# A change to a kernel

A Trainium2 kernel in raw Bass. Each change is traced through the code before it is run; then its result is given, and at the end why.

## The inputs

From the reference program:

~~~python
D_MODEL = 1024
BATCH = 1
SEQ = 512
DEPTH = 1
CHUNK = 64
SG_BLOCK = 128
A_WIDTH = 1024
A_GROUPS = 8
A_GROUP_DIM = A_WIDTH // A_GROUPS
B_WIDTH = 1024
B_GROUPS = 8
CONV_WIDTH = 3
D_FF = 4 * D_MODEL
N_BRANCHES = 2
EPS = 1e-6
IN_COLS = 2 * A_WIDTH + 3 * B_WIDTH + N_BRANCHES * D_MODEL
Q_BLOCK = 128
SB_HEAD_DIM = 64
SB_HEADS = (D_MODEL // 2) // SB_HEAD_DIM
SB_WIDTH = SB_HEADS * SB_HEAD_DIM
GLA_HEADS = 4
GLA_DV = (D_MODEL // 2) // GLA_HEADS
GLA_DK = GLA_DV // 2
GLA_VWIDTH = GLA_HEADS * GLA_DV
GLA_KWIDTH = GLA_HEADS * GLA_DK
GLA_GATE_RANK = 16
GLA_TAU = 16.0
MIX_WIDTH = SB_WIDTH + GLA_VWIDTH
D_FF_2 = 2816
N_MOD = 6
IN_SPLITS = (SB_WIDTH, SB_WIDTH, SB_WIDTH,
             GLA_KWIDTH, GLA_KWIDTH, GLA_VWIDTH,
             GLA_VWIDTH, GLA_GATE_RANK)
IN_WIDTH = sum(IN_SPLITS)
_drawn_inputs = setup_inputs
def setup_inputs(seed=0):
    out = dict(first_inputs(seed))
    for name, value in second_inputs(seed + 1).items():
        if name != "x":
            out[name + "_2"] = value
    return out
def setup_inputs(seed=0):
    import zlib
    import numpy as np
    out = dict(_drawn_inputs(seed))
    spreads = {}
    factors = {'b_gate': 8.0,
     'g_norm1_2': 2.686,
     'g_gla_out_2': 6.492,
     'g_norm2_2': 3.897,
     'b_conv_2': 8.0,
     'g_final_2': 2.878}
    for name, (base, spread) in spreads.items():
        noise = np.random.default_rng([zlib.crc32(name.encode()), seed]).standard_normal(out[name].shape)
        drawn = base * np.exp(spread * noise) if base else spread * noise
        out[name] = __import__('jax').numpy.asarray(drawn.astype(out[name].dtype))
    for name, factor in factors.items():
        out[name] = (out[name] * factor).astype(out[name].dtype)
    return out
~~~

## The kernel

This version passes the check below. Parts that the changes do not touch are left out, as marked.

~~~python
from contextlib import ExitStack
import concourse.bass as bass
from concourse import mybir
P = 128
S = 512
D = 1024
KT = D // P
HALF = KT // 2
HALF_S = S // 2
UNIT = 256
NBLK = S // P
EPS = 1e-6
F2 = 2816
SB_HEADS, SB_DIM = 8, 64
GLA_HEADS, DK, DV, CHUNK = 4, 64, 128, 64
NCH = S // CHUNK
RANK = 16
TAU = 16.0
NMOD = 6
F32 = mybir.dt.float32
F32R = mybir.dt.float32r
BF16 = mybir.dt.bfloat16
# ... lines 23 to 29 stand in the diff
NQ = sum(n for _, n in QUADS)
OPERANDS = [("x0", 8), ("n1", 8), ("u", 8), ("bg", 8), ("pb", 8), ("n2", 8), ("ff", 32), ("n3", 8), ("gla", 4),
            ("n4", 16), ("mlp", 16), ("last", 6)]
# ... lines 33 to 39 stand in the diff
C_NMIX, C_BGATE, C_NV, C_CONV, C_NFF, C_C, C_NFIN = 0, 8, 24, 32, 56, 64, 72
# ... lines 41 to 46 stand in the diff
HEADS_AT_ONCE = 2
PARTS = 4
ITEMS = [[(2, 0), (3, 2 * P)], [(1, 0)], [(0, 0)]]
N_ITEMS = len(ITEMS) * SB_HEADS // HEADS_AT_ONCE
TILE_KINDS = [("v", 4), ("q", 2), ("k", 2), ("gk", 2), ("gv", 4), ("q", 2), ("k", 2), ("gq", 2), ("gg", 4)]
MIX_TILES = []
# ... lines 53 to 66 left out
        for part, kind in ((0, "o"), (3, "turn_o")):
# ... lines 68 to 74 left out
    order += [("part", (4, 0, 6)), ("turn_v", 3), ("part", (4, 6, KT)), ("fg", 0), ("tile", 5), ("fg", 1), ("tile", 6), ("fg", 2), ("decayed", 0),
              ("tile", 7)]
    shaped, split = [], []
    for t in range(8, 24):
        for part in range(PARTS):
# ... lines 80 to 103 left out
def vector_order():
    def ends_tile(event):
        return event[0] == "tile" or (event[0] == "part" and event[1][2] == KT)
    order, held, late = [], None, []
    for event in MIXER:
        if event[0] in ("tile", "part"):
            if held is not None:
                order += [held] + late
            held, late = None, []
            if ends_tile(event):
                held = event
        elif held is None or event[0] in ("turn_v", "turn_k", "turn_gv", "turn_o", "z", "lo") or event in (("fg", 1), ("fg", 2)):
# ... lines 116 to 122 left out
    pair, kind = m // len(ITEMS), m % len(ITEMS)
    blocks = [(i, P * i, S - P * i, c0) for i, c0 in ITEMS[kind]]
    return pair, kind, blocks, sum(width for _, _, width, _ in blocks)
def build(nc, a, out):
    ctx = ExitStack()
    with ctx:
        def sb(name, cols, dt=F32, parts=P):
            return ctx.enter_context(nc.sbuf_tensor(name, [parts, cols], dt))
        def sem(name):
            return ctx.enter_context(nc.semaphore(name))
        scratch = ExitStack()
        under_hi0 = scratch.enter_context(nc.sbuf_tensor("under_hi0", [P, KT * S], F32))
# ... lines 135 to 154 stand in the diff
        mod = sb("modulation", NMOD * KT)
        scales = sb("mod_scales", 4 * KT)
        cvec = sb("c_silu", KT)
        ssum = sb("square_sums", S)
        spread = sb("inverse_rms_diagonals", S)
        rms = sb("rms_by_token", 2 * NBLK)
        tA = [sb(f"value{j}", S) for j in range(2)]
        tB = sb("evacuated", 2 * S)
        acc = sb("ada_sums", ADA)
        stat = sb("v_stats", 3 * NBLK)
# ... lines 165 to 167 left out
        ident = sb("identity", P)
# ... lines 169 to 173 left out
        before = sb("key_before_query", P)
        epsc = sb("eps", 1)
        def banks(name, n):
            return ctx.enter_context(nc.psum_tensor(name, [P, n * S], F32))[:, :]
        ps = [banks(f"bank{k}", 1) for k in range(2)]
        two_banks, two_aux = banks("bank23", 2), banks("aux01", 2)
        ps += [two_banks[:, k * S:(k + 1) * S] for k in range(2)]
        aux = [two_aux[:, k * S:(k + 1) * S] for k in range(2)] + [banks(f"aux{k}", 1) for k in (2, 3)]
# ... lines 182 to 199 left out
        gv_tok = kept[:, 4 * S:8 * S]
        vec_rows = shared[:, 0:4 * P]
        ws_rows = kept[:, 1024:2048]
        ssum3 = yb[:, 2 * S:3 * S]
        one = ones[:, 0:1]
        sq3 = [yb[:, S:2 * S], yb[:, 3 * S:4 * S]]
        scaled = [tA[0][:, :], tA[1][:, :], gk[0], gk[1]]
        mean_w, eps_sq = (columns2[:, n:n + 1] for n in range(2))
        def tb(j):
# ... lines 209 to 214 stand in the diff
            return table[:, bass.ds(c, n)]
        gain_loaded, vec_loaded, late_loaded, ws_loaded, small_loaded = (
            sem(n) for n in ("gain_loaded", "vec_loaded", "late_loaded", "ws_loaded", "small_loaded"))
        x_loaded = [sem(f"x_loaded{c}") for c in range(4)]
        consts, masks_begun = sem("consts"), sem("masks_begun")
        rows_turned, table_kept, ws_turned, ws_kept, x_turned, x_kept, act_kept = (
            sem(n) for n in ("rows_turned", "table_kept", "ws_turned", "ws_kept", "x_turned", "x_kept", "act_kept"))
        first_landed, first_hi, first_lo = sem("first_landed"), sem("first_hi"), sem("first_lo")
        c_ready, gain2_done = sem("c_ready"), sem("gain2_done")
        x_sumsq, v_gelu = sem("x_sumsq"), sem("v_gelu")
        raw_landed = [sem(f"raw_landed{j}") for j in range(2)]
        w_hi_done, w_lo_done, tile_done = sem("w_hi_done"), sem("w_lo_done"), sem("tile_done")
        bank_read = [sem(f"bank_read{k}") for k in range(4)]
        value, act_hi, operand = sem("value"), sem("act_hi"), sem("operand")
        sq_done, sum_added, sq3_done, sum3_added, norm_summed, rms_done, inv_done, norm_spread = (
            sem(n) for n in ("sq_done", "sum_added", "sq3_done", "sum3_added", "norm_summed", "rms_done", "inv_done",
                             "norm_spread"))
        v_turned, v_kept, v_sumsq, v_rms, v_inv, v_normed = (
            sem(n) for n in ("v_turned", "v_kept", "v_sumsq", "v_rms", "v_inv", "v_normed"))
        mixed, mix_biased, tap0, tap1, tap2 = (sem(n) for n in ("mixed", "mix_biased", "tap0", "tap1", "tap2"))
        ada_landed, ada_step, ada_turned, mod_done = (sem(n) for n in ("ada_landed", "ada_step", "ada_turned", "mod_done"))
        silu_done = sem("silu_done")
        rms_kept = sem("rms_kept")
        aux2_filled, aux2_read = sem("aux2_filled"), sem("aux2_read")
        gf_hi, gf_lo = sem("gf_hi"), sem("gf_lo")
        g_abs, g_exp, g_log, g_sp, g_cum, g_rest, g_dec, k_dec, g_state, o_sq, g_inv, g_scaled = (
            sem(n) for n in ("g_abs", "g_exp", "g_log", "g_sp", "g_cum", "g_rest", "g_dec", "k_dec", "g_state",
                             "o_sq", "g_inv", "g_scaled"))
        o_sum, o_log = sem("o_sum"), sem("o_log")
        reset_ready, gate_done = sem("reset_ready"), sem("gate_done")
        z_done, z_low, z_exp, z_log, sp_raw, sp_done, sp_hi, sp_lo, tri_done, w_exp, w_masked, pv_done, later_done = (
# ... lines 246 to 258 stand in the diff
            return hi0[:, 0:KT * 2 * RANK].rearrange("p (k e n) -> p k e n", e=2, n=RANK)[:, :, part, :]
        def heads(buf, c0, width):
            return buf.rearrange("p (e n) -> p e n", e=HEADS_AT_ONCE)[:, :, c0:c0 + width]
        def diagonals(buf, kind):
            if kind == 0:
                return buf.rearrange("p (e b n) -> p e b n", e=HEADS_AT_ONCE, n=2 * P)[:, :, :, 0:P]
            return heads(buf, 0, P)
        def x_free(d):
            return (act_kept, d // 2) if d >= 2 and d % 2 == 0 else (x_kept, d + 1 if d < 2 else (d + 3) // 2)
# ... lines 268 to 275 stand in the diff
            whole = [m for m in SUM if SUM[m] < SUM[name]]
# ... lines 277 to 282 stand in the diff
        def _(sp):
            xt = a["x"][0].rearrange("(b p) n -> p b n", p=P)
            def load_x(c):
                cs = slice(c * 2 * P, (c + 1) * 2 * P)
                sp.dma_start(gates[:, :].rearrange("p (b n) -> p b n", b=NBLK)[:, :, cs], xt[:, :, cs])\
                  .then_inc(x_loaded[c], 16)
            def unit(q, j, w, row_tile, column, k_tiles=KT):
                if not (isinstance(q, int) and q == 0):
                    sp.wait_ge(w_lo_done, 4 * (q - 1) + 2 * j + 2)
                sp.dma_start(raw[j][:, 0:k_tiles * UNIT].rearrange("p (k n) -> p k n", n=UNIT),
                             rows(w)[:, bass.ds(row_tile, k_tiles), bass.ds(column, UNIT)])\
                  .then_inc(raw_landed[j], 16)
            def columns(q0, w, c0, n=2):
# ... lines 296 to 318 left out
            with sp.Fori(0, 4) as c:
                for part in range(2):
                    with sp.Fori(0, 2) as i:
                        q = F["ff"] + 4 * c + 2 * part + i
                        for j in range(2):
                            if part == 0:
                                unit(q, j, a["w_ff1"][0], 0, D * c + 2 * UNIT * i + UNIT * j)
                            else:
                                unit(q, j, a["w_ff2"][0], KT * c, 2 * UNIT * i + UNIT * j)
            for u, c0 in enumerate(mixer_columns):
                unit(MIX_Q + u // 2, u % 2, a["w_in_2"][0], 0, c0)
            columns(F["out2"], a["w_out_2"][0], 0)
            w_up, w_down = a["w_up_2"][0], a["w_down_2"][0]
            with sp.Fori(0, 2) as c:
                with sp.Fori(0, 4) as i:
                    for j in range(2):
                        unit(F["mlp"] + 6 * c + i, j, w_up, 0, D * c + UNIT * i + F2 * j)
# ... lines 336 to 353 stand in the diff
            pool.memset(neg_tri[:, :].bitcast(F32), -1.0).then_inc(masks_begun, 1)
            pool.memset(before[:, :], 1.0).then_inc(masks_begun, 1)
            pool.wait_ge(masks_begun, 3)
            pool.affine_select(out=ident[:, :], in_=ident[:, :], compare_op=ALU.not_equal, fill=1.0, base=0,
                               pattern=[[-1, P]], channel_multiplier=1).then_inc(consts, 1)
# ... lines 359 to 363 left out
            pool.memset(mean_w, 1.0 / D).then_inc(consts, 1)
            pool.memset(eps_sq, EPS * EPS).then_inc(consts, 1)
            pool.memset(neg_one[:, :].bitcast(F32), -1.0).then_inc(consts, 1)
            pool.memset(epsc[:, :], EPS).then_inc(consts, 1)
# ... lines 368 to 370 left out
            pool.dma_start(mixb[:, :], a["b_s"][0].rearrange("g i -> (g i)").partition_broadcast(P)).then_inc(small_loaded, 16)
            for part in range(2):
                pool.dma_start(wfg[RANK * part:RANK * (part + 1), :], a["w_fg2_2"][0]).then_inc(small_loaded, 16)
            pool.dma_start(raw_gf[:, :].rearrange("p (k n) -> p k n", n=RANK),
                           rows(a["w_in_2"][0])[:, :, 6 * S:6 * S + RANK]).then_inc(small_loaded, 16)
            with pool.Fori(0, 16) as piece:
                pool.wait_ge(ada_step, 1 + KT * piece)
                pool.dma_start(ada_raw.rearrange("p (k n) -> p k n", n=ADA),
                               rows(a["w_ada_2"][0])[:, :, bass.ds(ADA * piece, ADA)]).then_inc(ada_landed, 16)
            for m in range(N_ITEMS):
                pool.wait_ge(w_exp, m + 1)
                e = diagonals(E[m % 3], m % len(ITEMS))
# ... lines 383 to 388 stand in the diff
                last = k_tiles if last is None else last
                if first == 0:
                    for k in tiles:
                        pe.wait_ge(w_lo_done, 4 * q + k + 1)
                        if free is not None:
                            pe.wait_ge(*free)
                        elif not (isinstance(q, int) and q == 0):
                            pe.wait_ge(bank_read[k], q)
                products(q, tiles, op, ready, first, last, k_tiles, bank)
            def products(q, tiles, op, ready, first, last, k_tiles=KT, bank=None):
                a_hi, a_lo = OP[op]
                for kt in range(first, last):
                    if ready is not None:
                        ready(kt)
                    ah, al = a_hi[:, kt * S:(kt + 1) * S], a_lo[:, kt * S:(kt + 1) * S]
                    for k in tiles:
                        wh, wl = w_hi[k][:, kt * P:(kt + 1) * P], w_lo[k][:, kt * P:(kt + 1) * P]
                        dst = ps[k] if bank is None else bank
# ... lines 407 to 415 left out
            def made(base):
                return lambda kt: pe.wait_ge(operand, base + kt + 1)
# ... lines 418 to 438 left out
            def turn(dst, src, signal):
                for b in range(NBLK):
                    mm = pe.transpose(dst[:, b * P:(b + 1) * P], src[:, b * P:(b + 1) * P], ident[:, :])
                mm.then_inc(signal, 1)
            def sum_squares(norm):
                if norm == "between":
                    pe.wait_ge(sum_added, summed(norm, 9))
                    for b in range(NBLK):
                        mm = pe.matmul(aux[0][:, b:b + 1], ssum[:, b * P:(b + 1) * P], mean_w, start=True, stop=True)
                    mm.then_inc(norm_summed, 1)
                    return
                if norm == "n3":
                    pe.wait_ge(sum3_added, 8)
                    sums, last = ssum3, sq3[1]
                else:
                    pe.wait_ge(sum_added, summed(norm, 8))
                    sums, last = ssum[:, :], tb(1)
                for b in range(NBLK):
                    pe.matmul(aux[0][:, b:b + 1], sums[:, b * P:(b + 1) * P], mean_w, start=(b == 0), stop=False,
                              skip_group_check=True)
                if norm == "n3":
                    pe.wait_ge(ada_step, 1 + KT * (NMOD * KT // 3))
                    turn_late_sums(ADA_LATE[0])
                    pe.wait_ge(sq3_done, 8)
                else:
                    pe.wait_ge(sq_done, squared(norm) + 8)
                for b in range(NBLK):
                    mm = pe.matmul(aux[0][:, b:b + 1], last[:, b * P:(b + 1) * P], mean_w, start=False,
                                   stop=(b == NBLK - 1), skip_group_check=True)
                mm.then_inc(norm_summed, 1)
# ... lines 469 to 630 left out
            for event in MIXER:
# ... lines 632 to 680 left out
                elif kind == "tri":
                    pair, which, blocks, width = item(n)
# ... lines 683 to 690 left out
                    for e in range(HEADS_AT_ONCE):
                        if which == 0:
                            for sp in halves:
                                mm = pe.matmul(zb[:, e * S + P:e * S + 2 * P], neg_one[:, :],
                                               sp[:, e * S + 2 * P:e * S + 3 * P], start=False, stop=True,
                                               skip_group_check=True)
                        else:
                            cols = (which + 1) * P
                            mm = pe.matmul(zb[:, e * S + P:e * S + P + cols], neg_one[:, :].bitcast(F32),
                                           later[which][:, e * cols:(e + 1) * cols], start=False, stop=True,
                                           skip_group_check=True)
                    mm.then_inc(tri_done, 1)
                elif kind == "pv":
                    pair, which, blocks, width = item(n)
# ... lines 705 to 726 left out
            def half_products(tiles, op, h, signal, ready=None, first=0, last=KT):
                a_hi, a_lo = OP[op]
                for kt in range(first, last):
                    if ready is not None:
                        ready(kt)
                    columns = slice(kt * S + h * HALF_S, kt * S + (h + 1) * HALF_S)
                    for k in tiles:
                        wh, wl = w_hi[k][:, kt * P:(kt + 1) * P], w_lo[k][:, kt * P:(kt + 1) * P]
                        dst = ps[k][:, tokens(h)]
# ... lines 736 to 779 left out
            for k in (2, 3):
                pe.wait_ge(w_lo_done, 4 * q + k + 1)
                pe.wait_ge(bank_read[k], q)
                half_products((k,), 1, 0, None)
            half_products((0, 1), 1, 1, tile_done, n4_made(1))
            for k in (2, 3):
                half_products((k,), 1, 1, tile_done)
            def mlp_round(c, first):
                with pe.Fori(first, 4) as i:
                    stream_quad(F["mlp"] + 6 * c + i, 1, n4_made(1))
                with pe.Fori(0, 2) as i:
                    stream_quad(F["mlp"] + 6 * c + 4 + i, 0, made(MADE["mlp"] + KT * c))
# ... lines 792 to 813 stand in the diff
                if k % 2 == 0:
                    act.wait_ge(raw_landed[k // 2], 16 * (q + 1))
                if not (isinstance(q, int) and q == 0):
                    act.wait_ge(tile_done, 4 * (q - 1) + k + 1)
                src = raw[k // 2][:, 0:k_tiles * UNIT].rearrange("p (k n) -> p k n", n=UNIT)
                act.activation(w_hi[k][:, 0:k_tiles * P].rearrange("p (k n) -> p k n", n=P),
                               src[:, :, k % 2 * P:(k % 2 + 1) * P], ACT.Copy).then_inc(w_hi_done, 1)
            def round_operand(op, n, src, shift=None):
                if shift is None:
                    act.activation(tile(OP[op][0], n), src, ACT.Copy).then_inc(act_hi, 1)
                else:
                    act.activation(tile(OP[op][0], n), src, ACT.Identity, bias=shift).then_inc(act_hi, 1)
            def square(norm, n, slot):
                act.wait_ge(sum_added, summed(norm, max(n, 1)))
                act.activation(tb(slot), tile(x, n), ACT.Square).then_inc(sq_done, 1)
            def norm(name, op, shift=None, meanwhile=None, preload=True):
                if preload:
                    act.preload_act_table(ACT.Sqrt)
                act.wait_ge(norm_summed, NORM[name])
                act.activation(rms[:, 0:NBLK], aux[0][:, 0:NBLK], ACT.Sqrt,
                               bias=eps_sq if name == "n3" else epsc[:, :]).then_inc(rms_done, 1)
                if meanwhile is not None:
                    meanwhile()
                if op is not None:
                    for n in range(KT):
                        act.wait_ge(value, VALUED[name] + n + 1)
                        round_operand(op, n, tA[n % 2][:, :], None if shift is None else mod[:, shift + n:shift + n + 1])
# ... lines 841 to 877 left out
            for b in range(NBLK):
                if b > 0:
                    act.wait_ge(x_sumsq, b)
                act.activation(tB[:, :], gates[:, b * D:(b + 1) * D], ACT.Square,
                               accum_out=stat[:, b:b + 1]).then_inc(x_sumsq, 1)
# ... lines 883 to 915 left out
            for n in range(8):
                q, k = F["u"] + n // 4, n % 4
                if n == 1:
                    act.wait_ge(v_kept, 8)
                    for b in range(NBLK):
                        if b > 0:
                            act.wait_ge(v_sumsq, b)
                        act.activation(tB[:, :], kept[:, b * D:(b + 1) * D], ACT.Square,
                                       accum_out=stat[:, b:b + 1]).then_inc(v_sumsq, 1)
# ... lines 925 to 962 left out
            def square_x(name):
                def work(n, q, k):
                    act.wait_ge(bank_read[k], q + 1)
                    act.wait_ge(sum_added, summed(name, n))
                    act.activation(tb(k % 2), tile(x, n), ACT.Square).then_inc(sq_done, 1)
                return work
# ... lines 969 to 1020 left out
            for event in MIXER:
# ... lines 1022 to 1062 left out
                elif kind == "decayed":
                    p = n
                    act.wait_ge(g_rest, p + 1)
                    act.activation(decay[:, p * NCH:(p + 1) * NCH], gate_e[p][:, CHUNK - 1:S:CHUNK], ACT.Exp,
                                   scale=-1.0 / TAU).then_inc(g_dec, 1)
# ... lines 1068 to 1086 left out
                elif kind == "sp":
                    width = item(n)[3]
# ... lines 1089 to 1092 left out
                elif kind == "tri":
                    pair, which, blocks, width = item(n)
# ... lines 1095 to 1117 left out
            def round_half(n, h):
                act.wait_ge(value, VALUED["n4"] + KT * h + n + 1)
                act.activation(tile(hi1, n)[:, tokens(h)], tA[n % 2][:, tokens(h)], ACT.Identity,
                               bias=mod[:, 3 * KT + n:3 * KT + n + 1]).then_inc(act_hi, 1)
# ... lines 1122 to 1144 left out
            def up_tile(q, k, val, n, conv_count, silu_count, value_count):
                ct = val if k < 2 else F2T // 2 + val
                act.activation(yb[:, k * S:(k + 1) * S], ps[k][:, :], ACT.Identity, bias=col(C_BCONV + ct),
                               scale=col(C_WCONV + 2 * F2T + ct)).then_inc(tap0, 1)
                return ct
            def up(q, i, c0, value_base, k_next=KT):
# ... lines 1151 to 1156 stand in the diff
                        act.activation(tb(k - 2), yb[:, k * S:(k + 1) * S], ACT.Silu).then_inc(silu_done, 1)
                        act.wait_ge(value, value_base + k - 1)
                        round_operand(0, 2 * i + k - 2, tA[k - 2][:, :])
            with act.Fori(0, 2) as c:
                with act.Fori(0, 4) as i:
                    up(F["mlp"] + 6 * c + i, i, KT * c + 2 * i, VALUED["mlp"] + KT * c + 2 * i)
                with act.Fori(0, 2) as i:
                    for k in range(4):
# ... lines 1165 to 1192 stand in the diff
                dve.wait_ge(w_hi_done, 4 * q + k + 1)
                src = raw[k // 2][:, 0:k_tiles * UNIT].rearrange("p (k n) -> p k n", n=UNIT)
                dve.tensor_tensor(w_lo[k][:, 0:k_tiles * P].rearrange("p (k n) -> p k n", n=P),
                                  src[:, :, k % 2 * P:(k % 2 + 1) * P],
                                  w_hi[k][:, 0:k_tiles * P].bitcast(F32).rearrange("p (k n) -> p k n", n=P),
                                  ALU.subtract).then_inc(w_lo_done, 1)
            def rest(op, n, src, made_before, shift=None, settle=True):
                dve.wait_ge(act_hi, made_before + 1)
                hi, lo = tile(OP[op][0], n).bitcast(F32), tile(OP[op][1], n)
                if shift is None:
                    dve.tensor_tensor(lo, src, hi, ALU.subtract).then_inc(operand, 1)
                else:
                    dve.scalar_tensor_tensor(out=lo, in0=src, scalar=shift, in1=hi, op0=ALU.add,
                                             op1=ALU.subtract).then_inc(operand, 1)
                if settle:
                    dve.wait_ge(operand, made_before + 1)
            def clear_sum():
                dve.memset(ssum[:, :], 0.0).then_inc(sum_added, 1)
            def add_square(name, n, slot):
                dve.wait_ge(sq_done, squared(name) + n + 1)
                dve.wait_ge(sum_added, summed(name, n + 1))
                dve.tensor_tensor(ssum[:, :], ssum[:, :], tb(slot), ALU.add).then_inc(sum_added, 1)
            def invert_rms(name, meanwhile=None):
                dve.wait_ge(rms_done, NORM[name] + 1)
                dve.reciprocal(rms[:, NBLK:2 * NBLK], rms[:, 0:NBLK]).then_inc(inv_done, 1)
                if meanwhile is not None:
                    meanwhile()
                dve.wait_ge(norm_spread, NORM[name] + 1)
            def norm(name, op, gain, shift=None, meanwhile=None):
                invert_rms(name, meanwhile)
# ... lines 1223 to 1230 stand in the diff
                        split(n - 1)
                if op is not None:
                    split(KT - 1)
            dve.wait_ge(rows_turned, 1)
            dve.tensor_copy(table[:, 0:KT], aux[1][:, 0:KT]).then_inc(table_kept, 1)
            dve.wait_ge(table_kept, 1)
# ... lines 1237 to 1239 left out
            def split_scaled_x(d):
                dve.wait_ge(act_hi, MADE["x0"] + d + 1)
                dve.scalar_tensor_tensor(out=tile(lo1, d), in0=tile(x, d), scalar=col(C_NMIX + d),
                                         in1=tile(hi1, d).bitcast(F32), op0=ALU.mult, op1=ALU.subtract).then_inc(operand, 1)
            def first_weights(k, half, ready, signal):
                dve.wait_ge(ready, k + 1)
                src = raw[0][:, half * HALF * UNIT:(half + 1) * HALF * UNIT].rearrange("p (k n) -> p k n", n=UNIT)
                part = slice(half * HALF * P, (half + 1) * HALF * P)
# ... lines 1248 to 1294 left out
            def mixed_value(g):
# ... lines 1296 to 1298 left out
                bias = mixb[:, g * P:(g + 1) * P].unsqueeze(1).to_broadcast([P, NBLK, P])
# ... lines 1300 to 1372 left out
            def all_but_last_square(name):
                def work(n, q, k):
                    if n < KT - 1:
                        add_square(name, n, k % 2)
                return work
# ... lines 1378 to 1504 left out
            for event in VECTOR_MIXER:
# ... lines 1506 to 1613 left out
                elif kind == "lo":
                    pair, which, blocks, width = item(n)
# ... lines 1616 to 1626 left out
            def grow_scaled(s):
                def work(n, q, k):
                    dve.scalar_tensor_tensor(out=tile(x, n), in0=ps[k][:, :], scalar=scales[:, bass.ds(s * KT + n, 1)],
                                             in1=tile(x, n), op0=ALU.mult, op1=ALU.add).then_inc(bank_read[k], 1)
                return work
# ... lines 1632 to 1636 left out
                    dve.wait_ge(tile_done, 4 * (F["out2"] + 1) + k + 1)
# ... lines 1638 to 1693 left out
            def up(q, i, c0, done, made_base, k_next=KT):
                for k in range(4):
# ... lines 1696 to 1704 left out
                    if k >= 2:
                        dve.wait_ge(silu_done, 2 * done + k - 1)
                        dve.wait_ge(bank_read[k - 2], q + 1)
                        dve.tensor_tensor(tA[k - 2][:, :], yb[:, (k - 2) * S:(k - 1) * S], tb(k - 2),
                                          ALU.mult).then_inc(value, 1)
                        rest(0, 2 * i + k - 2, tA[k - 2][:, :], made_base + 2 * i + k - 2)
            with dve.Fori(0, 2) as c:
                with dve.Fori(0, 4) as i:
                    up(F["mlp"] + 6 * c + i, i, KT * c + 2 * i, 4 * c + i, MADE["mlp"] + KT * c)
                with dve.Fori(0, 2) as i:
                    for k in range(4):
                        q = F["mlp"] + 6 * c + 4 + i
                        dve.wait_ge(tile_done, 4 * q + k + 1)
                        grow_scaled(3)(4 * i + k, q, k)
# ... lines 1719 to 1746 stand in the diff
def kernel(**inputs):
    import numpy as np
    from concourse import bacc
    from concourse.bass_utils import run_bass_kernel_spmd
    nc = bacc.Bacc("TRN2", target_bir_lowering=False, num_devices=1)
    arrays, aps = {}, {}
# ... lines 1753 to 1760 left out
~~~

## The check

Each version is built for the chip and then run in the instruction-level simulator with its race detector on. The run must end, and the outputs must be finite and agree with the reference within bounds. A version can fail by a data race, a semaphore race, a deadlock, NaN or inf, wrong values, a read of memory that it has not written, or a refusal by the build. The simulator fills memory that was never written with NaN and refuses most reads of bytes that still belong to an earlier tile.

## Change 1, to the kernel above

~~~diff
--- before.py
+++ after.py
@@ -23,7 +23,7 @@
 ALU = mybir.AluOpType
 ACT = mybir.ActivationFunctionType
 QUADS = [("v", 2), ("u", 2), ("ga", 2), ("pa", 2), ("cg", 2), ("xs", 2), ("bg", 2), ("gb", 2), ("pb", 2),
-         ("out", 2), ("ff", 16), ("w2", 6), ("out2", 2), ("mlp", 12), ("last_up", 3), ("last_down", 2)]
+         ("out", 2), ("ff", 16), ("w2", 6), ("out2", 2), ("mlp", 12), ("last_up", 3), ("last_down", 1)]
 FIRST = {}
 for _name, _n in QUADS:
     FIRST[_name] = sum(n for _, n in QUADS[:len(FIRST)])
@@ -33,7 +33,7 @@
 MADE = {}
 for _name, _n in OPERANDS:
     MADE[_name] = sum(n for _, n in OPERANDS[:len(MADE)])
-VALUES = [(name, n) for name, n in OPERANDS if name not in ("x0", "bg", "n2")] + [("final", 8)]
+VALUES = [(name, n) for name, n in OPERANDS if name not in ("x0", "bg", "n2")]
 VALUED = {}
 for _name, _n in VALUES:
     VALUED[_name] = sum(n for _, n in VALUES[:len(VALUED)])
@@ -41,6 +41,9 @@
 C_BADA, C_G1, C_BFG, C_GGLA, C_G2, C_GFIN = 128, 176, 184, 186, 190, 198
 C_WCONV, C_BCONV = 256, 388
 F2T = 2 * F2 // P
+LAST_K = (F2 - 2 * D) // P
+DOWN = [(0, 1), (1, 1), (0, 0), (1, 0), (2, 0), (2, 1), (3, 0), (3, 1)]
+DOWN_STEP = {part: n for n, part in enumerate(DOWN)}
 ADA = 3 * P
 ADA_NOW = 10
 ADA_LATE = [range(30, 37), range(37, 41), range(41, 48)]
@@ -135,20 +138,22 @@
         under_lo0 = scratch.enter_context(nc.sbuf_tensor("under_lo0", [P, KT * S], F32))
         scores_r = scratch.enter_context(nc.sbuf_tensor("scores_low", [P, 6 * S], F32R))
         yb_r = scratch.enter_context(nc.sbuf_tensor("scores_high", [P, 4 * S], F32R))
+        kept_r = scratch.enter_context(nc.sbuf_tensor("down_weights_hi", [P, LAST_K * S], F32R))
         scratch.close()
         hi0 = sb("operand_hi0", KT * S, F32R)
         lo0 = sb("operand_lo0", KT * S, F32R)
         shared = sb("ada_or_attention", 6 * S)
         yb = sb("conv_or_gate", 4 * S)
+        kept = sb("kept", KT * S)
         hi1 = sb("operand_hi1", KT * S, F32R)
         lo1 = sb("operand_lo1", KT * S, F32R)
         OP = [(hi0, lo0), (hi1, lo1)]
         raw = [sb(f"raw{j}", KT * UNIT) for j in range(2)]
-        w_hi = [sb(f"weights_hi{k}", KT * P, F32R) for k in range(4)]
-        w_lo = [sb(f"weights_lo{k}", KT * P, F32R) for k in range(4)]
+        w_hi_all = sb("weights_hi", 4 * KT * P, F32R)
+        w_lo_all = sb("weights_lo", 4 * KT * P, F32R)
+        w_hi, w_lo = ([w[:, k * KT * P:(k + 1) * KT * P] for k in range(4)] for w in (w_hi_all, w_lo_all))
         x = sb("x_features", KT * S)
         gates = sb("gates", KT * S)
-        kept = sb("kept", KT * S)
         mixw = sb("mix_weights", 8 * P)
         mixb = sb("mix_bias", 8 * P)
         table = sb("vector_table", 512)
@@ -209,6 +214,12 @@
             return tB[:, j * S:(j + 1) * S]
         X_BANKS = [aux[3], ps[3], ps[2], aux[2]]
         normed = [yb[:, 2 * S:3 * S], yb[:, 3 * S:4 * S]]
+        down_raw = gates[:, 0:LAST_K * S]
+        down_hi = kept_r[:, :]
+        down_lo = scores_r[:, 0:LAST_K * S]
+        gain_row, gate_row = mixw, mixb
+        gate_dram = nc.dram_tensor("gate_by_feature", (1, D), F32, kind="Internal").ap()
+        down_banks = [(aux[0], aux[1]), (aux[2], aux[3]), (ps[0], ps[1]), (ps[2], ps[3])]
         def tile(buf, n):
             return buf[:, bass.ds(n * S, S)]
         def col(c, n=1):
@@ -246,13 +257,17 @@
             sem(n) for n in ("z_done", "z_low", "z_exp", "z_log", "sp_raw", "sp_done", "sp_hi", "sp_lo", "tri_done", "w_exp",
                              "w_masked", "pv_done", "later_done"))
         attn_hi, attn_lo = sem("attn_hi"), sem("attn_lo")
-        out_turned, out_kept, out_written = sem("out_turned"), sem("out_kept"), sem("out_written")
-        act_scaled, dve_scaled = sem("act_scaled"), sem("dve_scaled")
+        rows_landed, gate_written = sem("rows_landed"), sem("gate_written")
+        raw_scaled = [sem(f"raw_scaled{j}") for j in range(2)]
+        down_landed, down_raw_scaled, down_hi_done, down_lo_done = (
+            sem(n) for n in ("down_landed", "down_raw_scaled", "down_hi_done", "down_lo_done"))
+        down_done, down_sq, down_bias, down_rms, down_inv, first_gained = (
+            sem(n) for n in ("down_done", "down_sq", "down_bias", "down_rms", "down_inv", "first_gained"))
+        out_written, act_scaled, dve_scaled = sem("out_written"), sem("act_scaled"), sem("dve_scaled")
         half_done, half_read, half_sq, half_sum = (sem(n) for n in ("half_done", "half_read", "half_sq", "half_sum"))
         block = ctx.enter_context(nc.Block())
         F = FIRST
         MIX_Q = F["w2"]
-        LAST_K = (F2 - 2 * D) // P
         mixer_columns = [2 * S, 2 * S + UNIT, 0, S, 3 * S + UNIT, 4 * S, 4 * S + UNIT, UNIT, S + UNIT, 3 * S,
                          5 * S, 5 * S + UNIT]
         def gate_columns(part):
@@ -268,8 +283,8 @@
         def mix_slot(kind):
             t = MIX_TILE[kind]
             return bank_read[t % 4], MIX_Q + t // 4 + 1
-        NORM = {name: n for n, name in enumerate(["n1", "n2", "n3", "between", "n4", "n4 late", "final"])}
-        SUM = {name: n for n, name in enumerate(["n2", "between", "n4", "final"])}
+        NORM = {name: n for n, name in enumerate(["n1", "n2", "n3", "between", "n4", "n4 late"])}
+        SUM = {name: n for n, name in enumerate(["n2", "between", "n4"])}
         def tokens(h):
             return slice(h * HALF_S, (h + 1) * HALF_S)
         def summed(name, n):
@@ -277,6 +292,7 @@
             return sum({"between": 9, "n4": 5}.get(m, 8) for m in whole) + n
         def squared(name):
             return sum(4 if m == "n4" else 8 for m in SUM if SUM[m] < SUM[name])
+        out_rows = [out[0][b * P:(b + 1) * P, :] for b in range(NBLK)]
         def rows(w):
             return w.rearrange("(k p) n -> p k n", p=P)
         @block.sync
@@ -336,18 +352,20 @@
                 with sp.Fori(0, 2) as i:
                     for j in range(2):
                         unit(F["mlp"] + 6 * c + 4 + i, j, w_down, KT * c, 2 * UNIT * i + UNIT * j)
+            sp.dma_start(down_raw.rearrange("p (k n) -> p k n", n=S), rows(w_down)[:, 2 * KT:2 * KT + LAST_K, S:2 * S])\
+              .then_inc(down_landed, 16)
             for i in range(3):
                 for j in range(2):
                     unit(F["last_up"] + i, j, w_up, 0, 2 * D + UNIT * i + F2 * j)
-            for i in range(2):
-                for j in range(2):
-                    unit(F["last_down"] + i, j, w_down, 2 * KT, 2 * UNIT * i + UNIT * j, LAST_K)
-            ov = out[0].rearrange("(b p) n -> p b n", p=P)
-            gv = gates[:, :].rearrange("p (b n) -> p b n", b=NBLK)
-            for b in (0, 2, 1, 3):
-                sp.wait_ge(act_scaled if b < 2 else dve_scaled, b % 2 + 1)
-                sp.dma_start(ov[:, b, :], gv[:, b, :]).then_inc(out_written, 16)
-            sp.wait_ge(out_written, 4 * 16)
+            for j in range(2):
+                unit(F["last_down"], j, w_down, 2 * KT, UNIT * j, LAST_K)
+            for b in range(NBLK):
+                sp.wait_ge(dve_scaled, 2 * b + 2 if b < 3 else 7)
+                if b < 3:
+                    sp.dma_start(out_rows[b], gates[:, b * D:(b + 1) * D]).then_inc(out_written, 16)
+                else:
+                    sp.dma_start(out_rows[b][:, S:D], gates[:, b * D + S:(b + 1) * D]).then_inc(out_written, 16)
+            sp.wait_ge(out_written, 5 * 16)
         @block.gpsimd
         def _(pool):
             pool.memset(ident[:, :], 0.0).then_inc(masks_begun, 1)
@@ -383,6 +401,23 @@
                 pool.affine_select(out=e, in_=e, compare_op=ALU.is_gt, fill=0.0, base=0,
                                    pattern=[[0, n] for n in e.shape[1:-1]] + [[1, P]],
                                    channel_multiplier=-1).then_inc(w_masked, 1)
+            pool.wait_ge(half_done, 1)
+            pool.dma_start(gain_row[:, :], a["g_final_2"].partition_broadcast(P)).then_inc(rows_landed, 16)
+            pool.wait_ge(mod_done, 7)
+            pool.dma_start(gate_dram[0].rearrange("(n p) -> p n", p=P), scales[:, 3 * KT:4 * KT],
+                           allow_slow_non_contiguous=True).then_inc(gate_written, 16)
+            pool.wait_ge(gate_written, 16)
+            pool.dma_start(gate_row[:, :], gate_dram[0].partition_broadcast(P)).then_inc(rows_landed, 16)
+            def gate_weights(buf, width, c0, signal):
+                w = buf[:, 0:LAST_K * width].rearrange("p (k n) -> p k n", n=width)
+                pool.tensor_tensor(w, w, gate_row[:, c0:c0 + width].unsqueeze(1).to_broadcast([P, LAST_K, width]),
+                                   ALU.mult).then_inc(signal, 1)
+            pool.wait_ge(rows_landed, 2 * 16)
+            pool.wait_ge(down_landed, 16)
+            gate_weights(down_raw, S, S, down_raw_scaled)
+            for j in range(2):
+                pool.wait_ge(raw_landed[j], 16 * (F["last_down"] + 1))
+                gate_weights(raw[j], UNIT, UNIT * j, raw_scaled[j])
         @block.tensor
         def _(pe):
             def stream(q, tiles, op, ready=None, k_tiles=KT, first=0, last=None, free=None, bank=None):
@@ -792,22 +827,42 @@
             mlp_round(0, 1)
             mlp_round(1, 0)
             quads("last_up", 1, MADE["n4"] + KT, 3)
-            def turn_out(n):
-                pe.wait_ge(value, VALUED["final"] + n + 1)
-                if n >= 2:
-                    pe.wait_ge(out_kept, n - 1)
-                turn(aux[2 + n % 2], tA[n % 2], out_turned)
-            for i in range(2):
-                q = F["last_down"] + i
-                stream(q, (0, 1), 0, made(MADE["last"]), LAST_K)
-                if i == 1:
-                    turn_out(3)
-                for k in (2, 3):
-                    stream(q, (k,), 0, None, LAST_K)
-                    for n in ((4 * i, 4 * i + 1) if k == 2 else (4 * i + 2,)):
-                        turn_out(n)
-            sum_squares("final")
-            turn_out(7)
+            def turn_block(b):
+                if b >= 2:
+                    for k in (2 * b - 4, 2 * b - 3):
+                        pe.wait_ge(bank_read[k], F["last_down"])
+                for n in range(KT):
+                    pe.matmul(down_banks[b][n // 4][:, n % 4 * P:(n % 4 + 1) * P], tile(x, n)[:, b * P:(b + 1) * P],
+                              ident[:, :], start=(n % 4 == 0), stop=True, is_transpose=True, skip_group_check=True)
+            def down_products(parts, ready=None):
+                a_hi, a_lo = OP[0]
+                for kt in range(LAST_K):
+                    if ready is not None:
+                        ready(kt)
+                    for b, half in parts:
+                        ah, al = (op[:, kt * S + b * P:kt * S + (b + 1) * P] for op in (a_hi, a_lo))
+                        dst = down_banks[b][half]
+                        if half == 0:
+                            wh, wl = (w[:, :].rearrange("p (t k n) -> p t k n", t=4, n=P)[:, :, kt, :]
+                                      for w in (w_hi_all, w_lo_all))
+                            dst = dst.rearrange("p (t n) -> p t n", n=P)
+                        else:
+                            wh, wl = (w[:, kt * S:(kt + 1) * S] for w in (down_hi, down_lo))
+                        for lhs, rhs in ((ah, wh), (al, wh), (ah, wl)):
+                            mm = pe.matmul(dst, lhs, rhs, start=False, stop=(kt == LAST_K - 1), skip_group_check=True)
+                        if kt == LAST_K - 1:
+                            mm.then_inc(down_done, 1)
+            for b in (0, 1):
+                turn_block(b)
+            pe.wait_ge(down_lo_done, 3)
+            down_products(DOWN[0:2], made(MADE["last"]))
+            for k in range(4):
+                pe.wait_ge(w_lo_done, 4 * F["last_down"] + k + 1)
+            down_products(DOWN[2:3])
+            turn_block(2)
+            turn_block(3)
+            for part in DOWN[3:]:
+                down_products([part])
         @block.scalar
         def _(act):
             def weights(q, k, k_tiles=KT):
@@ -1151,6 +1206,8 @@
                 for k in range(4):
                     act.wait_ge(tile_done, 4 * q + k + 1)
                     up_tile(q, k, c0 + k % 2, None, None, None, None)
+                    if k_next == LAST_K:
+                        act.wait_ge(raw_scaled[k // 2], 1)
                     weights(q + 1, k, k_next)
                     if k >= 2:
                         act.wait_ge(bank_read[k], q + 1)
@@ -1165,28 +1222,28 @@
                         weights(F["mlp"] + 6 * c + 4 + i + 1, k)
             for i in range(3):
                 up(F["last_up"] + i, i, 2 * KT + 2 * i, VALUED["last"] + 2 * i, LAST_K if i == 2 else KT)
+                for piece in ((0, 1), (2,), ())[i]:
+                    act.wait_ge(down_raw_scaled, 1)
+                    act.activation(down_hi[:, piece * D:(piece + 1) * D], down_raw[:, piece * D:(piece + 1) * D],
+                                   ACT.Copy).then_inc(down_hi_done, 1)
             act.preload_act_table(ACT.Sqrt)
-            out_rows = gates[:, :].rearrange("p (b n) -> p b n", b=NBLK)
-            def keep_out(n):
-                act.wait_ge(out_turned, n + 1)
-                act.activation(out_rows[:, :, n * P:(n + 1) * P],
-                               aux[2 + n % 2][:, :].rearrange("p (b n) -> p b n", b=NBLK), ACT.Copy).then_inc(out_kept, 1)
-            for i in range(2):
-                for k in range(4):
-                    n = 4 * i + k
-                    square_x("final")(n, F["last_down"] + i, k)
-                    if i == 0:
-                        weights(F["last_down"] + 1, k, LAST_K)
-                    if n >= 2:
-                        keep_out(n - 2)
-            keep_out(6)
-            norm("final", None, preload=False)
-            keep_out(7)
-            act.wait_ge(inv_done, NORM["final"] + 1)
-            act.wait_ge(out_kept, KT)
-            for b in range(2):
-                act.activation(out_rows[:, b, :], out_rows[:, b, :], ACT.Copy,
-                               scale=rms[:, NBLK + b:NBLK + b + 1]).then_inc(act_scaled, 1)
+            for n, (b, half) in enumerate(DOWN):
+                act.wait_ge(down_done, n + 1)
+                if n >= 2:
+                    act.wait_ge(down_sq, n - 1)
+                act.activation(tb(n % 2), down_banks[b][half], ACT.Square,
+                               accum_out=stat[:, 2 * b + half:2 * b + half + 1]).then_inc(down_sq, 1)
+                if n == max(DOWN_STEP[b, e] for e in range(2)):
+                    act.wait_ge(down_sq, n + 1)
+                    act.wait_ge(down_bias, b + 1)
+                    act.activation(rms[:, b:b + 1], stat[:, 2 * b + half:2 * b + half + 1], ACT.Sqrt,
+                                   bias=stat[:, KT + b:KT + b + 1], scale=1.0 / D).then_inc(down_rms, 1)
+            act.wait_ge(first_gained, 1)
+            act.wait_ge(down_inv, NBLK)
+            act.activation(gates[:, 3 * D:3 * D + S], gates[:, 3 * D:3 * D + S], ACT.Copy,
+                           scale=rms[:, 2 * NBLK - 1:2 * NBLK]).then_inc(act_scaled, 1)
+            act.wait_ge(act_scaled, 1)
+            act.dma_start(out_rows[3][:, 0:S], gates[:, 3 * D:3 * D + S]).then_inc(out_written, 16)
         @block.vector
         def _(dve):
             def weights(q, k, k_tiles=KT):
@@ -1223,8 +1280,6 @@
                 def split(n):
                     rest(op, n, tA[n % 2][:, :], MADE[name] + n, None if shift is None else mod[:, shift + n:shift + n + 1])
                 for n in range(KT):
-                    if op is None and n >= 2:
-                        dve.wait_ge(out_turned, n - 1)
                     dve.scalar_tensor_tensor(out=tA[n % 2][:, :], in0=tile(x, n), scalar=gain(n), in1=aux[1][:, :],
                                              op0=ALU.mult, op1=ALU.mult).then_inc(value, 1)
                     if op is not None and n >= 1:
@@ -1719,28 +1774,28 @@
                         weights(q + 1, k)
             for i in range(3):
                 up(F["last_up"] + i, i, 2 * KT + 2 * i, 8 + i, MADE["last"], LAST_K if i == 2 else KT)
-            clear_sum()
-            for i in range(2):
-                for k in range(4):
-                    q = F["last_down"] + i
-                    dve.wait_ge(tile_done, 4 * q + k + 1)
-                    n = 4 * i + k
-                    grow_scaled(3)(n, q, k)
-                    if n >= 2:
-                        dve.wait_ge(out_turned, n - 1)
-                    dve.wait_ge(bank_read[k], q + 1)
-                    dve.tensor_scalar(tA[k % 2][:, :], tile(x, n), col(C_GFIN + n), None, ALU.mult).then_inc(value, 1)
-                    if i == 0:
-                        weights(q + 1, k, LAST_K)
-                    all_but_last_square("final")(n, q, k)
-            dve.wait_ge(rms_done, NORM["final"] + 1)
-            dve.reciprocal(rms[:, NBLK:2 * NBLK], rms[:, 0:NBLK]).then_inc(inv_done, 1)
-            dve.wait_ge(inv_done, NORM["final"] + 1)
-            dve.wait_ge(out_kept, KT)
-            out_rows = gates[:, :].rearrange("p (b n) -> p b n", b=NBLK)
-            for b in (2, 3):
-                dve.tensor_scalar(out_rows[:, b, :], out_rows[:, b, :], rms[:, NBLK + b:NBLK + b + 1], None,
-                                  ALU.mult).then_inc(dve_scaled, 1)
+                for piece in ((0, 1), (2,), ())[i]:
+                    dve.wait_ge(down_hi_done, piece + 1)
+                    columns = slice(piece * D, (piece + 1) * D)
+                    dve.tensor_tensor(down_lo[:, columns], down_raw[:, columns], down_hi[:, columns].bitcast(F32),
+                                      ALU.subtract).then_inc(down_lo_done, 1)
+            def gained(b, half, signal):
+                inverse = rms[:, NBLK + b:NBLK + b + 1] if signal is dve_scaled else 1.0
+                columns = slice(half * S, (half + 1) * S)
+                dve.scalar_tensor_tensor(out=gates[:, b * D:(b + 1) * D][:, columns], in0=down_banks[b][half], scalar=inverse,
+                                         in1=gain_row[:, columns], op0=ALU.mult, op1=ALU.mult).then_inc(signal, 1)
+            for b in range(NBLK):
+                first, second = sorted(range(2), key=lambda e: DOWN_STEP[b, e])
+                dve.wait_ge(down_sq, DOWN_STEP[b, first] + 1)
+                dve.tensor_scalar(stat[:, KT + b:KT + b + 1], stat[:, 2 * b + first:2 * b + first + 1], 1.0 / D, EPS,
+                                  ALU.mult, ALU.add).then_inc(down_bias, 1)
+                if b == 3:
+                    gained(b, first, first_gained)
+                dve.wait_ge(down_rms, b + 1)
+                dve.reciprocal(rms[:, NBLK + b:NBLK + b + 1], rms[:, b:b + 1]).then_inc(down_inv, 1)
+                dve.wait_ge(down_inv, b + 1)
+                for half in ((1,) if b == 3 else (0, 1)):
+                    gained(b, half, dve_scaled)
 INPUTS = ["x", "norm_mix_g", "w_in", "b_gate", "norm_v_g", "w_s", "b_s", "conv_w", "w_proj_a", "w_proj_b", "w_out",
           "norm_ff_g", "w_ff1", "w_ff2", "norm_final_g", "c_2", "w_ada_2", "b_ada_2", "g_norm1_2", "w_in_2", "w_fg2_2", "b_fg2_2",
           "g_gla_out_2", "w_out_2", "g_norm2_2", "w_up_2", "w_conv_2", "b_conv_2", "w_down_2", "g_final_2"]
~~~

### Trace

1. Hunks in order.
 - QUADS: last_down 2→1, which shifts nothing before it. VALUES loses "final".
 - Constants: LAST_K = (2816-2048)/128 = 6, DOWN, DOWN_STEP.
 - Memory: `kept` moves after `yb`; `kept_r` (F32R, 6·S) is added to the scratch stack; four `w_hi`/`w_lo` tensors become slices of one each.
 - Names: down_raw (gates), down_hi, down_lo, gain_row/gate_row (mixw/mixb), gate_dram, down_banks.
 - Semaphores: out_turned/out_kept removed, fourteen added. NORM and SUM lose "final".
 - SP: down_raw load, one last_down quad, new stores. Pool: two row loads, a DRAM bounce, weight scaling.
 - PE: turn_block and down_products. ACT: raw_scaled wait, down_hi pieces, squares, roots, one scale and store. DVE: down_lo pieces, bias, reciprocal, gained.

2. Aliasing. Scratch order is 8S, 8S, 6S, 4S, 6S. Real order is hi0 8S, lo0 8S, shared 6S, yb 4S, kept 8S. `kept_r` therefore lies on kept[:, 0:6S], and scores_r on shared. Total bytes are unchanged, since kept only moves and the weights keep their size. F32R outputs are written under F32R names: ACT into down_hi, DVE into down_lo.

3. When does the load of down_raw overwrite gates[:, 0:3072]? SP reaches it after the last mlp unit, which waits on w_lo_done of the quad before. DVE and ACT are then deep in the second MLP, past every printed gates user. The middle uses of gates, kept and shared are in omitted lines; the printed MLP code touches only yb, tB, tA, x and the weights.

4. Pool. `pool.wait_ge(half_done, 1)` precedes overwriting mixw. half_done comes from the half-token products, whose operands follow the whole mixer, so mixw and mixb readers are finished. The gate row goes scales → gate_dram, `wait_ge(gate_written, 16)`, then the broadcast; `wait_ge(rows_landed, 2 * 16)` is the full count of both DMAs, so no partial count can satisfy it. Whether `mod_done` 7 covers scales[3KT:] cannot be seen, as its increments are left out; a DMA of g_final_2 as [P, 1024] needs that input to hold 1024 elements, which the printed lines also do not show.
 The scaling is SBUF-only elementwise work with three-dimensional views, legal on GPSIMD. Gate index: "(n p) -> p n" puts feature n·128+p at gate_dram[n·128+p], and columns c0.. match: down_raw takes S..1023, raw[j] takes 256j..256j+255.

5. Can Pool's in-place scaling race with readers of raw[j]? ACT executes `act.wait_ge(raw_scaled[k // 2], 1)` only when k_next is 6, i.e. last_up i=2. Then weights writes w_hi, and DVE waits w_hi_done before reading raw. Ordered. Is there a cycle? Pool needs raw_landed[j] ≥ 16(F+1); SP issues that unit after w_lo_done 4(q-1)+2j+2, produced during up i=1. ACT at the end of up i=0 waits down_raw_scaled, whose load SP issued before any last_up unit. No engine in this chain waits on a later ACT action, so no cycle.

6. Split pieces. ACT makes pieces 0,1 after i=0 and 2 after i=1; DVE waits down_hi_done 1, 2, 3; PE waits `down_lo_done, 3`. 3·1024 = 3072 = 6·512 covers all.

7. turn_block. For b=0,1 there is no wait at all. Is x final? PE started last_up i=0 only with bank_read[k] ≥ F["last_up"], and the last mlp down quad's bank_read is incremented by grow_scaled's x write itself. So x is complete. aux banks last served n4 norms and, in aux[3], the attention products, whose consumers precede operands that PE awaited. For b=2, k=0,1 and for b=3, k=2,3 wait for F["last_down"], the count after last_up i=2: right banks ps[0..3].

8. Accumulation onto transposes. The first transpose in each bank has start=True, clearing the bank's bits; the next three have start=False on clear columns, thus overwrite. The Trainium skill's PSUM page states that an fp32 transpose did set the bits, the exception being bf16/fp8. So the start=False products add onto x. Each bank holds one group: eight banks, eight (block, half) parts. No second start hits a bank.

9. Product indexing. lhs is hi0[kt·512 + 128b ..], [K,128 tokens]; rhs half 0 is w_all[t, kt, n], where t=k is feature tile 0..3 and stride 1024 per tile, kt<6 written. Half 1 is down_hi[kt·512 ..]. Output is [tokens, 512 features] in one bank. The three hi/lo products match the earlier scheme. Readiness: made(MADE["last"]) for kt=0..5 covers operands; w_lo_done for k=0..3 covers half 0 before DOWN[2].

10. Counts. down_done: the pair gives 1, 2 at kt=5; then (0,0)=3, (1,0)=4, … (3,1)=8, same as ACT's n+1. tb slot: n=2 waits down_sq 1, n=7 waits 6; fine. Before n=0, tB's last reader is DVE's SiLU multiply, and ACT waited for that value.

11. Statistic. stat has 12 columns: 0..7 sums, 8..11 bias. b=0: first is half 1 (step 0); DVE waits down_sq 1, writes col 8. ACT at n=2 waits down_sq 3 and down_bias 1, and takes sqrt(stat[0]/D + col 8): both halves plus EPS once. At n=3 ACT waits down_bias 2; DVE first finishes b=0 on down_rms 1, already issued. Middle: b=2 at n=5. Last: b=3 at n=7, bias from step 6. A cycle would need DVE awaiting a later ACT item: at b=3 DVE awaits down_sq 7, preceding ACT's wait for down_bias 4. None.

12. PSUM conflicts. gained(b) for b<3 reads after down_rms b+1, so after both squares. gained(3, 0) follows down_sq 7, so ACT has left ps[2] and PE is in ps[3]. Each vector instruction has one PSUM input. gain_row reaches DVE through rows_landed → Pool → raw_scaled → ACT → w_hi_done.

13. Output. gated rows b=0..2 overwrite down_raw, whose readers finished before down_lo_done 3. dve_scaled reaches 2, 4, 6, 7; SP waits exactly those. The half (3,0) is multiplied by gain alone, then by ACT with rms[:, 7] after down_inv 4, and stored after act_scaled. Stores: four by SP, one by ACT, 80 in all.

14. Removed waits. out_turned goes also from DVE `norm`; the removed `final` paths held its producers. No printed wait remains on tile_done of last_down. Slicing w_hi[k] again is slicing an access pattern, as ps[k] already is.

15. Weighing: no fault was followed to an end. The riskiest new access is the accumulation on transposed x, closed by `start=(n % 4 == 0)` and the fp32 bit rule. Residual doubt lies in mod_done 7, the shape of g_final_2, and hidden users of gates, kept and shared. The forecast is a pass.

Verdict before the run: it passes the check (chance of passing: 82 in 100).

### Result

The version passed the check. It also gave the right result on a Trainium2 chip.

## Why change 1 passed

A near version was refused by the build:

~~~text
ValueError: Your last dimension for gate_row ap.ap=[[1, 128], [128, 8]] isn't contiguous! This results in O(n) DMAs for 1 element each. Fix or silence with `dma_start(..., allow_slow_non_contiguous=True)` or `with nc.allow_non_contiguous_dma(reason=...)`, which add [1, 1] padding
  line 1813, in kernel: build(nc, aps, out)
  line 368, in build: @block.gpsimd
  line 406, in _: pool.dma_start(gate_dram[0].rearrange("(n p) -> p n", p=P), scales[:, 3 * KT:4 * KT]).then_inc(gate_written, 16)
~~~

From that version to this one (the hunks that bear on the fault; 6 others are left out):

~~~diff
--- before.py
+++ after.py
@@ -404,5 +405,6 @@
             pool.dma_start(gain_row[:, :], a["g_final_2"].partition_broadcast(P)).then_inc(rows_landed, 16)
             pool.wait_ge(mod_done, 7)
-            pool.dma_start(gate_dram[0].rearrange("(n p) -> p n", p=P), scales[:, 3 * KT:4 * KT]).then_inc(gate_written, 16)
+            pool.dma_start(gate_dram[0].rearrange("(n p) -> p n", p=P), scales[:, 3 * KT:4 * KT],
+                           allow_slow_non_contiguous=True).then_inc(gate_written, 16)
             pool.wait_ge(gate_written, 16)
             pool.dma_start(gate_row[:, :], gate_dram[0].partition_broadcast(P)).then_inc(rows_landed, 16)
~~~

The place that could most easily have been refused is the DRAM bounce of the gate. `scales[:, 3 * KT:4 * KT]` is [128, 8], and `gate_dram[0].rearrange("(n p) -> p n", p=P)` makes the DRAM side [[1, 128], [128, 8]]: its last dimension steps 128 elements, so each of the 1024 values is a run of its own. The near version issued the same transfer without the opt-in, and the builder stopped at that line with "isn't contiguous! This results in O(n) DMAs for 1 element each". This version adds `allow_slow_non_contiguous=True`, one of the remedies that the message names.

The rule that decides is the builder's, stated in the message. The Trainium skill's DMA page agrees on the cost: a strided last dimension lowers to one descriptor per element. It is slow, not wrong.

The values also land in order: feature n·128+p goes to that index of `gate_dram`. `pool.wait_ge(gate_written, 16)` then holds the broadcast into `gate_row` until the full count, and `pool.wait_ge(rows_landed, 2 * 16)` holds the multiplication until both rows are in. The check passed, and the chip gave the right result.

The trace in hindsight. The forecast was right. No step's conclusion proved false here. Step 3's list of what the printed MLP code touches is short: it leaves out the operand tiles of `hi0` and `lo0` that `round_operand` and `rest` write, which lie outside gates, kept and shared. Recounted: 14 new semaphores, 6·512 = 3072 columns split in three pieces, `dve_scaled` at 2, 4, 6 and 7, and five stores for 80.

Step 4 came to the deciding transfer and checked its index and its waits, but it never asked whether a DRAM view whose last dimension steps 128 is accepted. It thus passed over `allow_slow_non_contiguous=True`, the argument on which the build depended. Step 8 closed the accumulation risk soundly with the fp32 bit rule.

Steps 3, 4 and 7 rested partly on left-out lines. The result settles for this run the doubts over `mod_done` 7, the shape of `g_final_2`, and hidden users of gates, kept and shared.

To carry over. When a change adds a DMA through a rearranged DRAM view, write out the view's steps; if the last dimension is not contiguous, look for the explicit opt-in that the builder demands, then check the index map and the full completion wait before the data is read back.
